# A change to a kernel

A Trainium2 kernel in raw Bass. Each change is traced through the code before it is run; then its result is given, and at the end why.

## The inputs

From the reference program:

~~~python
D_MODEL = 1024
BATCH = 1
SEQ = 256
DEPTH = 1
MOBA_HEADS = 8
MOBA_HEAD_DIM = 64
MOBA_WIDTH = MOBA_HEADS * MOBA_HEAD_DIM
MOBA_ROT_DIM = MOBA_HEAD_DIM // 4
MOBA_BLOCK = 256
MOBA_TOPK = 3
MOBA_Q_CHUNK = 128
MLA_HEADS = 8
MLA_NOPE = 64
MLA_ROPE = 32
MLA_V = 64
MLA_Q_LORA = 384
MLA_KV_LORA = 256
MLA_WIDTH = MLA_HEADS * MLA_V
MLA_Q_BLOCK = 128
ROPE_THETA = 500000.0
D_FF = 4 * D_MODEL
EPS = 1e-6
IN_WIDTH = 3 * MOBA_WIDTH + MLA_Q_LORA + MLA_KV_LORA + MLA_ROPE + 2 * D_MODEL
DEPTH_2 = 2
N_MIXERS = 2
HG_HEADS = 8
HG_DK = D_MODEL // HG_HEADS
HG_DV = D_MODEL // HG_HEADS
HG_KDIM = HG_HEADS * HG_DK
HG_VDIM = HG_HEADS * HG_DV
HG_CHUNK = 64
N_HGRN = (DEPTH_2 + 1) // 2
LRU_WIDTH = D_MODEL
LRU_BLOCKS = 4
LRU_BW = LRU_WIDTH // LRU_BLOCKS
CONV_WIDTH = 4
LRU_C = 8.0
N_LRU = DEPTH_2 // 2
D_FF_2 = ((8 * D_MODEL // 3 + 255) // 256) * 256
_drawn_inputs = setup_inputs
def setup_inputs(seed=0):
    out = dict(first_inputs(seed))
    for name, value in second_inputs(seed + 1).items():
        if name != "x":
            out[name + "_2"] = value
    return out
def setup_inputs(seed=0):
    import zlib
    import numpy as np
    out = dict(_drawn_inputs(seed))
    spreads = {}
    factors = {'b_gate': 8.0,
     'norm_mix_2': 3.044,
     'norm_ffn_2': 4.676,
     'norm_final_2': 8.176,
     'hgrn_lb_2': 8.0,
     'hgrn_norm_2': 7.107,
     'lru_conv_b_2': 14.922,
     'lru_ba_2': 64.0,
     'lru_bx_2': 64.0}
    for name, (base, spread) in spreads.items():
        noise = np.random.default_rng([zlib.crc32(name.encode()), seed]).standard_normal(out[name].shape)
        drawn = base * np.exp(spread * noise) if base else spread * noise
        out[name] = __import__('jax').numpy.asarray(drawn.astype(out[name].dtype))
    for name, factor in factors.items():
        out[name] = (out[name] * factor).astype(out[name].dtype)
    return out
~~~

## The kernel

This version passes the check below. Parts that the changes do not touch are left out, as marked.

~~~python
import numpy as np
import concourse.bass as bass
from concourse import mybir
from contextlib import ExitStack
F32 = mybir.dt.float32
F32R = mybir.dt.float32r
I32 = mybir.dt.int32
U8 = mybir.dt.uint8
ALU = mybir.AluOpType
ACT = mybir.ActivationFunctionType
AX = mybir.AxisListType.X
EPS = 1e-6
# ... lines 13 to 18 left out
R_PRE_MIX, R_POST_MIX, R_PRE_MLP, R_POST_MLP = 0, 1024, 2048, 3072
# ... lines 20 to 74 left out
def lay_chunk(w, key):
    if key[0] == "a":
        _, name, col, width, k, n = key
        return w[name][128 * k:128 * (k + n), col:col + width].reshape(n, 128, width).transpose(1, 0, 2)
    if key[0] == "s":
        _, pairs, kt = key
        return np.concatenate([w[name][:, 128 * f:128 * f + 128].reshape(kt, 128, 128).transpose(1, 0, 2)
                               for name, f in pairs], axis=1)
    if key[0] == "d":
        _, name, j = key
        return w[name][256 * j:256 * j + 256].reshape(2, 128, 1024).transpose(1, 0, 2)
    return np.concatenate([w[name][key[1]].reshape(2, 128, 256).transpose(1, 0, 2)
                           for name in ("lru_wa", "lru_wx")], axis=1)
def program(nc, x_d, pos_d, w_d, cols_d, rows_d, const_d, out_d):
    NRAW, NHL = 3, 4
    chunks = chunk_list()
    offs = np.concatenate([[0], np.cumsum([128 * wd for _, wd in chunks])]).tolist()
    at = {key: i for i, (key, _) in enumerate(chunks)}
    TOK = (slice(0, 128), slice(128, 256))
# ... lines 94 to 97 left out
    def numbered(*keys):
        return {key: n + 1 for n, key in enumerate(keys)}
# ... lines 100 to 104 left out
        return at[("d", name, j)]
    STAGES = ("pre_mlp", "mix0", "ffn0", "mix1", "ffn1")
    FLIP = numbered(*[("mix", t, g) for t in (0, 1) for g in (0, 1)],
                    *[(k, t, 0) for t in (0, 1) for k in ("cq", "ck")],
                    *[(k, t, 0) for t in (0, 1) for k in ("mq", "mk")],
                    *[("lq", t, g) for t in (0, 1) for g in (0, 1)],
                    *[(s, t, g) for s in ("merged", "pre_mlp", "mix0", "heads", "ffn0", "mix1", "ffn1")
                      for t in (0, 1) for g in (0, 1)])
# ... lines 113 to 126 stand in the diff
    POWER = numbered(*keys)
    HALF = numbered("cq", "ck", "q", "k", "vb", "lq0", "lq1", "va", *[("gate", n) for n in range(4)],
                    ("a", 0), ("b", 0), ("a", 1), ("b", 1), "w_out", "pre_mlp", "w_down", "mix0", ("hg", 1), ("hg", 2),
                    ("hg", 3), "hgrn_w_out", "ffn0", "ffn_out0", "mix1", "lru_w_out", "ffn1", "ffn_out1")
    COPY = numbered(*[(k, t) for k in ("cq", "ck", "q", "vb", "lq0", "lq1", "va", "pre_mlp", "mix0")
                      for t in (0, 1)], ("hg1", 0), ("hg1", 1),
                    *[(k, t) for k in ("ffn0", "mix1", "ffn1") for t in (0, 1)])
    RESID = numbered(*[(s, t, c) for s in STAGES + ("final",) for t in (0, 1) for c in (0, 1)])
    POST = numbered(*[(s, t, c) for s in ("pre_mlp", "mix0") for t in (0, 1) for c in (0, 1)])
    TURN = numbered(*[(s, t) for s in ("pre_mlp", "ffn0", "mix1", "ffn1") for t in (0, 1)])
    BC = {k: 16 * n for k, n in numbered("pre_mix", "q_norm", "post_mix", "post_mlp", "h_norm", "final").items()}
    BG = {k: 16 * n for k, n in numbered("b_gate", "pre_mlp", "mix0", "ffn0", "mix1", "ffn1").items()}
    MLPS = (("relu", 16), ("glu0", 11), ("glu1", 11))
    HID = numbered(*[(s, j) for s, n in MLPS for j in range(n)])
    GLU = numbered(*[(s, j) for s, n in MLPS[1:] for j in range(n)])
    SUMMED = numbered(*[("relu", j) for j in range(2, 16)], *[(s, f) for s, n in MLPS[1:] for f in range(2, 2 * n)])
# ... lines 143 to 145 left out
    with ctx:
        def sb(name, shape, dt=F32):
            return ctx.enter_context(nc.sbuf_tensor(name, shape, dt))
        def sem(name):
            return ctx.enter_context(nc.semaphore("s_" + name))
        raw = sb("raw", [128, NRAW, 2048])
        wH = sb("wH", [128, NHL, 2048], F32R)
        wL = sb("wL", [128, NHL, 2048], F32R)
        xr = sb("xr", [128, 2, 1024])
        xn = sb("xn", [128, 2, 1024])
# ... lines 156 to 158 left out
        bc = sb("bc", [128, 1024])
        ident = sb("ident", [128, 128])
        amask = sb("amask", [128, 384])
        hmask = sb("hmask", [128, 8, 128], U8)
# ... lines 163 to 166 left out
        FF = sb("FF", [128, 14848])
        ps = ctx.enter_context(nc.psum_tensor("ps", [128, 8, 512], F32))
        spare_slots = [[nc.alloc_sbuf_tensor_at(f"spare{off}", [128, 2048], F32R, offset=ff_at + 4 * off)[:, :]
                        for off in offs_hl] for offs_hl in ((4096, 9216), (11264, 0))]
        def weight_slot(i):
            if i in SPARE:
                return spare_slots[SPARE[i]]
            return wH[:, ring_slot[i], :], wL[:, ring_slot[i], :]
# ... lines 175 to 181 stand in the diff
        squared, meaned, powered, normed, posted, resid = (
            sem(n) for n in ("squared", "meaned", "powered", "normed", "posted", "resid"))
        act_own, dve_own, pool_own = sem("act_own"), sem("dve_own"), sem("pool_own")
        angle, roped, lat, lat_k, q_turned = (sem(n) for n in ("angle", "roped", "lat", "lat_k", "q_turned"))
        kr_pe, kr_act = sem("kr_pe"), sem("kr_act")
        scored, score_in, maxed, exped, scaled = (sem(n) for n in ("scored", "score_in", "maxed", "exped", "scaled"))
        p_flip, p_in, mixed, o_hi, o_lo = (sem(n) for n in ("p_flip", "p_in", "mixed", "o_hi", "o_lo"))
        gated, gate_done, branch_a, branch_b, merged_done = (
            sem(n) for n in ("gated", "gate_done", "branch_a", "branch_b", "merged"))
        relued, summed, hid_in, hid_hi, hid_lo, glu_sig, glu_mul = (
            sem(n) for n in ("relued", "summed", "hid_in", "hid_hi", "hid_lo", "glu_sig", "glu_mul"))
        bound_act, bound_dve = sem("bound_act"), sem("bound_dve")
        ac_zero, hg_sig, hg_in, leveled, hg_q, hg_k, gathered = (
            sem(n) for n in ("ac_zero", "hg_sig", "hg_in", "leveled", "hg_q", "hg_k", "gathered"))
        g_sig, g_mul, head_out, cross, cross_in, head_sq, head_sum, head_mul, head_norm = (
            sem(n) for n in ("g_sig", "g_mul", "head_out", "cross", "cross_in", "head_sq", "head_sum", "head_mul",
                             "head_norm"))
        y_gelu, conv, u_hi, u_lo, gate_sig, gate_x = (
            sem(n) for n in ("y_gelu", "conv", "u_hi", "u_lo", "gate_sig", "gate_x"))
        tanh_in, exp_in, root_in, fade, decay, scan_out, h_hi, h_lo = (
            sem(n) for n in ("tanh_in", "exp_in", "root_in", "fade", "decay", "scan_out", "h_hi", "h_lo"))
        act = (aH, aL)
        stat = [0]
        def stats(n):
# ... lines 206 to 212 stand in the diff
        lbt, ct = stats(40), stats(48)
        mx, e0, e1, lb, om = (lbt[:, 8 * i:8 * i + 8] for i in range(5))
        nl, z, w1, lw, c4, c8 = (ct[:, 8 * i:8 * i + 8] for i in range(6))
        posi = FF[:, 0:2].bitcast(I32)
        invf = FF[:, 16:40]
# ... lines 218 to 223 stand in the diff
        va = FF[:, 0:1024].rearrange("p (t n) -> p t n", t=2)
        mqT = FF[:, 1024:2048].rearrange("p (k t) -> p k t", k=4)
        mkT = FF[:, 2048:3072].rearrange("p (k t) -> p k t", k=4)
        vb = FF[:, 3072:4096].rearrange("p (t n) -> p t n", t=2)
        gates = FF[:, 4096:8192].rearrange("p (t n) -> p t n", t=2)
        ckr = FF[:, 9152:9728].rearrange("p (t n) -> p t n", t=2)
        rtmp = FF[:, 9728:10752]
        lkT = FF[0:96, 10752:12800].rearrange("p (h t) -> p h t", h=8)
        lqT = FF[0:96, 12800:14848].rearrange("p (h t) -> p h t", h=8)
        qk = xn
        qk4 = qk[:, :, :].rearrange("p t (h d) -> p t h d", d=64)
        lq = xn[:, :, 0:768].rearrange("p t (h d) -> p t h d", d=96)
        kr4 = ckr[:, :, 256:288].unsqueeze(2)
        bgate = xn[:, :, :].rearrange("p t n -> p (t n)")
# ... lines 238 to 241 left out
        at_t = FF[:, 8384:10688]
        sm = [at_t[:, i * 384:(i + 1) * 384] for i in range(3)]
        pT = [at_t[:, 1152 + i * 384:1536 + i * 384] for i in range(2)]
        bc2 = FF[:, 13824:14848]
        merged = xn
        mtmp = FF[:, 0:1024].rearrange("p (t n) -> p t n", t=2)
        hid = [tuple(RR[:, (2 * j + i) * 512:(2 * j + i + 1) * 512].rearrange("p (f t) -> p f t", f=2)
                     for i in range(2)) for j in range(4)]
        htmp = [FF[:, j * 1024:j * 1024 + 1024].rearrange("p (a f t) -> p a f t", a=2, f=2) for j in range(2)]
        pre = [FF[:, 2048 + 512 * j:2560 + 512 * j].rearrange("p (f t) -> p f t", f=2) for j in range(2)]
        glu = [FF[:, 2048 + 1024 * j:3072 + 1024 * j].rearrange("p (f a t) -> p f a t", f=2, a=2) for j in range(2)]
        Q = FF[:, 0:2048].rearrange("p (h t) -> p h t", h=8)
        K = FF[:, 2048:4096].rearrange("p (h t) -> p h t", h=8)
        E0 = FF[:, 4096:6144]
        E1 = FF[:, 6144:7168]
        V = FF[:, 7168:9216].rearrange("p (t n) -> p t n", t=2)
        G = FF[:, 9216:11264].rearrange("p (t n) -> p t n", t=2)
        AC = FF[:, 11264:13312].rearrange("p (h t) -> p h t", h=8)
# ... lines 260 to 264 left out
        def buf(off, width, count):
            return [FF[:, off + 2 * width * i:off + 2 * width * (i + 1)].rearrange("p (f t) -> p f t", f=2)
# ... lines 267 to 289 left out
        def _(e):
            done = [0]
            def load(upto):
                for i in range(done[0], upto):
                    if i >= NRAW:
                        e.wait_ge(hi, i - NRAW + 1)
                        e.wait_ge(lo, i - NRAW + 1)
                    wd = chunks[i][1]
                    e.dma_start(raw[:, i % NRAW, 0:wd], w_d[offs[i]:offs[i + 1]].rearrange("(p n) -> p n", p=128)
                                ).then_inc(raw_in[i % NRAW], 16)
                done[0] = upto
            def row(dst, off, width, done_sem):
# ... lines 302 to 318 stand in the diff
            load(9)
            e.wait_ge(lat, 4)
            row(bc[:, :], R_POST_MIX, 1024, bc_in)
            load(19)
            e.wait_ge(flip_hi, FLIP["lq", 1, 1])
            row(bgate, R_BGATE, 2048, bg_in)
            load(28)
            e.wait_ge(o_lo, 8)
            row(bc2, R_PRE_MLP, 1024, bg_in)
            load(37)
            e.wait_ge(normed, NORM["pre_mlp", 1, 1])
            row(bc2, R_MIX0, 1024, bg_in)
            row(bc[:, :], R_POST_MLP, 1024, bc_in)
            load(69)
            e.wait_ge(normed, NORM["mix0", 1, 1])
            row(bc2, R_FFN0, 1024, bg_in)
            row(bc[:, :], R_HNORM, 1024, bc_in)
            load(89)
            e.wait_ge(normed, NORM["ffn0", 1, 1])
            row(bc2, R_MIX1, 1024, bg_in)
            load(122)
            e.wait_ge(normed, NORM["mix1", 1, 1])
            row(bc2, R_FFN1, 1024, bg_in)
            load(138)
            e.wait_ge(normed, NORM["ffn1", 1, 1])
            row(bc[:, :], R_FINAL, 1024, bc_in)
            load(len(chunks))
            for t in range(2):
                for c in range(2):
                    e.wait_ge(normed, NORM["final", t, c])
                    e.dma_start(out_d[128 * t:128 * t + 128, 512 * c:512 * c + 512],
                                xn[:, t, 512 * c:512 * c + 512]).then_inc(out_done, 16)
            e.wait_ge(out_done, 64)
        @block.gpsimd
        def _(e):
            own = [0]
            def mean_power(key, inv):
                n = 8 if key[0] == "heads" else 1
                out = power[key]
                ss = head_ss[key[1]] if key[0] == "heads" else sum_sq[key]
                own[0] += 1
                e.tensor_scalar(out, ss, inv, EPS, ALU.mult, ALU.add).then_inc(pool_own, 1)
                e.wait_ge(pool_own, own[0])
                minus_half = consts[:, 0:1].to_broadcast([128, n]) if n > 1 else consts[:, 0:1]
                e.tensor_tensor(out, out, minus_half, ALU.pow).then_inc(powered, 1)
# ... lines 364 to 369 stand in the diff
                e.wait_ge(squared, SQUARE["lat", n])
                mean_power(("lat", n), 1.0 / (384 if n < 2 else 256))
            for t in range(2):
                row_power(("post_mix", t))
                row_power(("pre_mlp", t))
            for t in range(2):
                row_power(("post_mlp", t))
                row_power(("mix0", t))
            e.wait_ge(used, a_at("hgrn_w_in", 2048, 512, 8)[1] + 1)
            e.memset(AC, 0.0).then_inc(ac_zero, 1)
            for lev in range(1, 8):
                hs = HS[lev]
                n = 1024 // (2 * hs)
                for g in range(2):
                    e2 = EE[(lev + 1) % 2][g][:, 0:2 * n].rearrange("p (n w) -> p n w", w=2)
                    k2 = FF[:, 2048 + 1024 * g:3072 + 1024 * g].rearrange(
# ... lines 386 to 398 left out
            for t in range(2):
                row_power(("ffn0", t))
            for t in range(2):
                row_power(("mix1", t))
# ... lines 403 to 405 left out
            def lru_decay(n):
                e.wait_ge(fade, n + 1)
                e.tensor_scalar(RG[n], RG[n], -1.0, 1.0, ALU.mult, ALU.add).then_inc(decay, 1)
# ... lines 409 to 418 left out
        def _(e):
            done = [0]
            def split(upto):
                for i in range(done[0], upto):
                    if i in ring_before:
                        e.wait_ge(used, ring_before[i] + 1)
                    e.wait_ge(raw_in[i % NRAW], 16 * (i // NRAW + 1))
                    wd = chunks[i][1]
                    e.activation(weight_slot(i)[0][:, 0:wd], raw[:, i % NRAW, 0:wd], ACT.Copy).then_inc(hi, 1)
                done[0] = upto
            def square(key, out, src, scale=1.0 / 32.0):
                e.activation(out, src, ACT.Square, scale=scale, accum_out=sum_sq[key]).then_inc(squared, 1)
            def from_flip(key, dst, bank, n, width=128):
                _, t, g = key
                e.wait_ge(flip, FLIP[key])
                pv = ps[0:width, bank, 0:128 * n].rearrange("p (k t) -> p k t", t=128)
# ... lines 435 to 452 stand in the diff
            copy(cq[:, 1, :], 1, 384)
            e.wait_ge(angle, 2)
            e.activation(sn, rr, ACT.Sin).then_inc(roped, 1)
            e.activation(cs, ab, ACT.Sin, scale=-1.0, bias=consts[:, 1:2]).then_inc(roped, 1)
            split(6)
            e.wait_ge(half, HALF["ck"])
            copy(ckr[:, 0, :], 2, 288)
            e.wait_ge(used, at["a", "w_in", 1920, 288, 4, 4] + 1)
            copy(ckr[:, 1, :], 3, 288)
            for n, (src, width, g0, name) in enumerate(((cq, 384, 0, "cq"), (cq, 384, 0, "cq"),
                                                        (ckr, 256, 384, "ck"), (ckr, 256, 384, "ck"))):
                e.wait_ge(copied, COPY[name, n % 2])
                square(("lat", n), gates[:, n % 2, g0:g0 + width], src[:, n % 2, 0:width], 1.0)
            split(8)
            e.wait_ge(half, HALF["q"])
            e.wait_ge(flip_lo, FLIP_LO["mix", 1, 1])
# ... lines 469 to 472 left out
            for t in range(2):
                from_flip(("cq", t, 0), cqT, 4 + t, 3)
                from_flip(("ck", t, 0), ckT, 6 + t, 2)
# ... lines 476 to 478 left out
            for g in range(2):
                e.activation(lkT[0:64, 4 * g:4 * g + 4, :].rearrange("p (b h) t -> p b (h t)", b=2),
                             ps[0:64, 4 + 2 * g:6 + 2 * g, :], ACT.Copy).then_inc(k_copied, 1)
            split(13)
            e.wait_ge(half, HALF["vb"])
# ... lines 484 to 489 left out
            for n in range(2):
                split(14 + n)
                e.wait_ge(half, HALF[f"lq{n}"])
# ... lines 493 to 498 left out
            e.wait_ge(half, HALF["va"])
# ... lines 500 to 515 left out
            def probs_in(i):
# ... lines 517 to 519 left out
                e.activation(pT[i % 2], ps[:, 6 + i % 2, 0:384], ACT.Copy).then_inc(p_in, 1)
# ... lines 521 to 547 left out
            def stage_norm(name, post, t, y_done):
# ... lines 549 to 555 left out
                e.wait_ge(resid, RESID[name, t, 0])
                square((name, t, 0), square_out[:, 0:512], xr[:, t, 0:512])
            def stage(name, post, y_done, first, chunk, s0, s1, to_tile):
# ... lines 559 to 570 left out
                e.wait_ge(half, HALF[name])
# ... lines 572 to 575 left out
            def w_out_done(t):
                if t == 0:
                    e.wait_ge(half, HALF["w_out"])
                else:
                    e.wait_ge(used, d_at("w_out", 3) + 1)
            def w_down_done(t):
                if t == 0:
                    e.wait_ge(half, HALF["w_down"])
# ... lines 584 to 588 left out
            for j in range(16):
                r, q = htmp[j % 2][:, 0], htmp[j % 2][:, 1]
                if j < 2:
                    e.wait_ge(turn, TURN["pre_mlp", 1])
# ... lines 593 to 601 left out
                e.activation(hid[j % 4][0], q, ACT.Copy).then_inc(hid_hi, 1)
# ... lines 603 to 629 left out
            for n in range(1, 4):
                b = 2 if n % 2 else 0
                ck = a_at("hgrn_w_in", 2048 + 512 * n, 512, 8)
                split(ck[1] + 4)
                for t in range(2):
                    if t == 0:
                        e.wait_ge(half, HALF["hg", n])
                    else:
                        e.wait_ge(used, ck[1] + 1)
# ... lines 639 to 665 left out
            def gated_mlp(layer, stage_name):
                name = f"glu{layer}"
                for j in range(11):
# ... lines 669 to 683 left out
                    e.activation(hid[j % 4][0], q, ACT.Copy).then_inc(hid_hi, 1)
# ... lines 685 to 688 left out
            stage("ffn0", None, no_wait, "ffn_first0", a_at("ffn_first0", 0, 512, 8)[1], 84, 86,
# ... lines 690 to 692 left out
            stage("mix1", None, no_wait, "lru_w_in", a_at("lru_w_in", 1024, 512, 8)[1], 117, 119,
                  lambda t: xn[:, t, 0:512])
            def lru_split(n):
# ... lines 696 to 698 left out
                e.activation(uP[n % 2][0], UC[n], ACT.Copy).then_inc(u_hi, 1)
# ... lines 700 to 725 left out
            def lru_hidden(n):
# ... lines 727 to 729 left out
                e.activation(hP[n % 3][0], WW[n], ACT.Copy).then_inc(h_hi, 1)
# ... lines 731 to 772 left out
            stage("ffn1", None, no_wait, "ffn_first1", a_at("ffn_first1", 0, 512, 8)[1], 133, 135,
                  lambda t: xn[:, t, 0:512])
# ... lines 775 to 779 left out
        def _(e):
            done, own = [0], [0]
            def split(upto):
                for i in range(done[0], upto):
                    e.wait_ge(hi, i + 1)
                    wd = chunks[i][1]
                    h, l = weight_slot(i)
                    e.tensor_tensor(l[:, 0:wd], raw[:, i % NRAW, 0:wd], h[:, 0:wd].bitcast(F32), ALU.subtract
                                    ).then_inc(lo, 1)
                done[0] = upto
            def linked(instruction):
                own[0] += 1
                instruction.then_inc(dve_own, 1)
            def settle():
                e.wait_ge(dve_own, own[0])
            def low_half(dst, src, high):
                return e.tensor_tensor(dst, src, high.bitcast(F32), ALU.subtract)
            def from_flip(key, dst, bank, n):
                _, t, g = key
                pv = ps[:, bank, 0:128 * n].rearrange("p (k t) -> p k t", t=128)
                ks = slice(4 * g, 4 * g + n)
                e.wait_ge(flip_hi, FLIP[key])
                low_half(dst[1][:, ks, TOK[t]], pv, dst[0][:, ks, TOK[t]]).then_inc(flip_lo, 1)
            def half_row(x, t, c):
                return x[:, t, 512 * c:512 * c + 512]
            def mean(key, t):
# ... lines 806 to 824 stand in the diff
                                ).then_inc(normed, 1)
                e.scalar_tensor_tensor(half_row(xn, t, 1), half_row(xr, t, 1), power[name, t], gain[:, 512:1024],
                                       ALU.mult, ALU.mult).then_inc(normed, 1)
            def table(x, heads, width, start):
                v = x.rearrange("p (t f) -> p t f", t=2)[:, :, start:start + width]
                return v.unsqueeze(2).to_broadcast([128, 2, heads, width])
            def rotate(v1, v2, heads, width, start, tmp, last):
                c, s = table(cs, heads, width, start), table(sn, heads, width, start)
                n = 2 * heads * width
                a, b = (tmp[:, i * n:(i + 1) * n].rearrange("p (t h f) -> p t h f", t=2, h=heads) for i in range(2))
                linked(e.tensor_tensor(a, v1, s, ALU.mult))
                linked(e.tensor_tensor(b, v2, s, ALU.mult))
                settle()
                linked(e.tensor_tensor(v1, v1, c, ALU.mult))
                linked(e.tensor_tensor(v2, v2, c, ALU.mult))
                settle()
                linked(e.tensor_tensor(v1, v1, b, ALU.subtract))
# ... lines 842 to 860 stand in the diff
                linked(e.tensor_scalar(ang[:, 24 * t:24 * t + 24], invf, posf[:, t:t + 1], None, ALU.mult))
            settle()
            linked(e.tensor_scalar(nn, ang, 1.0 / TWO_PI, MAGIC, ALU.mult, ALU.add))
            settle()
            linked(e.tensor_scalar(nn, nn, MAGIC, None, ALU.subtract))
            settle()
            src = ang
            for part in (PI_1, PI_2, PI_3):
                linked(e.scalar_tensor_tensor(rr, nn, -part, src, ALU.mult, ALU.add))
                settle()
                src = rr
            e.tensor_scalar(rr, rr, 3.1415925, -3.1415925, ALU.min, ALU.max).then_inc(angle, 1)
            e.wait_ge(angle, 1)
            e.scalar_tensor_tensor(ab, rr, -1.0, rr, ALU.mult, ALU.max).then_inc(angle, 1)
            split(6)
            e.wait_ge(bc_in, BC["q_norm"])
            for n, (src, width, g0) in enumerate(((cq, 384, 0), (cq, 384, 0), (ckr, 256, 384), (ckr, 256, 384))):
                e.wait_ge(powered, POWER["lat", n])
                s = src[:, n % 2, 0:width]
# ... lines 880 to 885 stand in the diff
            e.tensor_copy(qk[:, 1, 512:1024], ps[:, 3, 0:512]).then_inc(lat_k, 1)
            for t in range(2):
                from_flip(("cq", t, 0), cqT, 4 + t, 3)
                from_flip(("ck", t, 0), ckT, 6 + t, 2)
            e.wait_ge(copied, COPY["q", 1])
            e.wait_ge(lat_k, 2)
            e.wait_ge(roped, 2)
# ... lines 893 to 895 left out
            rotate(kr4[:, :, :, 0:16], kr4[:, :, :, 16:32], 1, 16, 8, FF[:, 10240:10368], q_turned)
            e.wait_ge(copied, COPY["lq1", 1])
            e.wait_ge(q_turned, 2)
            rotate(lq[:, :, :, 64:80], lq[:, :, :, 80:96], 8, 16, 8, FF[:, 9728:10752], q_turned)
            def score_rows(i):
# ... lines 901 to 907 left out
                e.scalar_tensor_tensor(sm[j], ps[:, 4 + i % 2, 0:384], 0.125 if i < 8 else 96 ** -0.5, amask[:, :],
                                       ALU.mult, ALU.add).then_inc(score_in, 1)
# ... lines 910 to 912 left out
            def scale_rows(i):
                j, m = i % 3, head_m[i % 3]
                e.wait_ge(exped, 2 * i + 2)
                linked(e.reciprocal(m[:, 4:6], m[:, 2:4]))
                settle()
                e.tensor_scalar(sm[j][:, 0:128], sm[j][:, 0:128], m[:, 4:5], None, ALU.mult).then_inc(scaled, 1)
                e.tensor_scalar(sm[j][:, 128:384], sm[j][:, 128:384], m[:, 5:6], None, ALU.mult).then_inc(scaled, 1)
            def gate_rows(n, t):
                if t == 0:
                    e.wait_ge(half, HALF["gate", n])
# ... lines 923 to 927 left out
                e.tensor_tensor(gates[:, t, s], ps[:, 2 + t, :], bgate[:, s], ALU.add).then_inc(gated, 1)
# ... lines 929 to 952 left out
            def merge(n, t):
                d = merged[:, t, 512 * n:512 * n + 512]
                if t == 0:
                    e.wait_ge(half, HALF["a", n])
# ... lines 957 to 962 left out
                if t == 0:
                    e.wait_ge(half, HALF["b", n])
# ... lines 965 to 970 left out
                e.tensor_tensor(d, d, mtmp[:, t, :], ALU.add).then_inc(merged_done, 1)
# ... lines 972 to 982 left out
            def stage_rows(name, t, y_done):
                for c in range(2):
# ... lines 985 to 988 left out
                    e.tensor_tensor(half_row(xr, t, c), ps[:, 2 * t + c, :], half_row(xr, t, c), ALU.add
                                    ).then_inc(resid, 1)
            def stage_rows_post(name, post, t, s0):
# ... lines 992 to 994 left out
                if t == 0:
                    e.wait_ge(bc_in, BC[post])
# ... lines 997 to 1000 left out
                e.wait_ge(squared, SQUARE[post, t, 1])
                mean(post, t)
                with_gain(1)
                e.wait_ge(powered, POWER[post, t])
                for c in range(2):
                    e.wait_ge(posted, POST[name, t, c])
                    e.scalar_tensor_tensor(half_row(xr, t, c), half_row(xn, t, c), power[post, t],
                                           half_row(xr, t, c), ALU.mult, ALU.add).then_inc(resid, 1)
# ... lines 1009 to 1021 left out
            def out_done_wait(name, j):
                def wait(t):
                    if t == 0:
                        e.wait_ge(half, HALF[name])
# ... lines 1026 to 1029 left out
            def lower_bounds(piece):
                l0, l1 = cols[:, C_LB0:C_LB0 + 8], cols[:, C_LB1:C_LB1 + 8]
                lam = cols[:, C_LAM:C_LAM + 8]
                if piece == 0:
                    linked(e.tensor_tensor(mx, l0, l1, ALU.max))
                    settle()
                    e.tensor_tensor(e0, l0, mx, ALU.subtract).then_inc(bound_dve, 1)
                    e.tensor_tensor(e1, l1, mx, ALU.subtract).then_inc(bound_dve, 1)
# ... lines 1038 to 1046 left out
                elif piece == 2:
                    e.wait_ge(bound_act, 2)
                    e.tensor_scalar(w1, z, 1.0, None, ALU.add).then_inc(bound_dve, 1)
# ... lines 1050 to 1071 left out
            for j in range(16):
# ... lines 1073 to 1076 left out
                else:
# ... lines 1078 to 1081 left out
                    e.tensor_reduce(pre[j % 2], both_halves(b), AX, ALU.add).then_inc(summed, 1)
# ... lines 1083 to 1096 left out
            for h in range(8):
# ... lines 1098 to 1103 left out
                e.tensor_scalar(E[:, h, :], E[:, h, :], om[:, c], lb[:, c], ALU.mult, ALU.add).then_inc(hg_in, 1)
# ... lines 1105 to 1138 left out
            def g_rows(n, t):
# ... lines 1140 to 1142 left out
                if n == 2 and t == 0:
                    e.wait_ge(bc_in, BC["h_norm"])
                e.wait_ge(g_mul, 4 * (n - 2) + 2 * t + 1)
                e.tensor_tensor(d, d, bc[:, 512 * n - 1024:512 * n - 512], ALU.mult).then_inc(g_mul, 1)
# ... lines 1147 to 1157 left out
            def heads(t):
# ... lines 1159 to 1161 left out
                e.tensor_reduce(head_ss[t], v, AX, ALU.add).then_inc(head_sum, 1)
# ... lines 1163 to 1167 left out
                e.wait_ge(powered, POWER["heads", t])
# ... lines 1169 to 1180 left out
            def gated_mlp(layer):
                name = f"glu{layer}"
                def add_halves(j, f):
                    b = wide_bank(f)
                    e.wait_ge(used, pair_at(f"ffn_in{layer}", f, 22 + f) + 1)
                    e.tensor_reduce(glu[j % 2][:, f % 2], both_halves(b), AX, ALU.add).then_inc(summed, 1)
# ... lines 1187 to 1208 left out
            stage("ffn0", None, out_done_wait("hgrn_w_out", 3), 84)
            gated_mlp(0)
            split(115)
            stage("mix1", None, out_done_wait("ffn_out0", 10), 117)
            def lru_conv(n):
                if n < 2:
                    e.wait_ge(turn, TURN["mix1", 1])
# ... lines 1216 to 1218 left out
                for back in range(4):
                    if back:
                        settle()
                    for c in range(2):
# ... lines 1223 to 1230 left out
                        else:
                            e.scalar_tensor_tensor(d, v, wc, d, ALU.mult, ALU.add).then_inc(conv, 1)
# ... lines 1233 to 1237 left out
            def lru_fade(n):
                e.wait_ge(exp_in, 2 * n + 2)
                e.scalar_tensor_tensor(flat(RG[n]), flat(QQ[n]), 1.0, flat(VV[n]), ALU.add, ALU.mult).then_inc(fade, 1)
# ... lines 1241 to 1299 left out
            e.wait_ge(bc_in, BC["final"])
# ... lines 1301 to 1304 left out
        def _(e):
            def weights(i):
                e.wait_ge(hi, i + 1)
                e.wait_ge(lo, i + 1)
                return weight_slot(i)
            def held(i):
                return weight_slot(i)
# ... lines 1312 to 1315 left out
            def a_part(w, width, lhs, t, k, j0, j1, kt, bank):
                h, l = w
                for j in range(j0, j1):
                    c = slice(j * width, (j + 1) * width)
                    last = mm3(ps[:, bank, 0:width], (lhs[0][:, k + j, TOK[t]], lhs[1][:, k + j, TOK[t]]),
                               (h[:, c], l[:, c]), k + j == 0, k + j == kt - 1)
                return last
            def s_part(i, rhs, outs, kt=8):
                h, l = weights(i)
                for n, out in enumerate(outs):
                    for k in range(kt):
                        c = slice((kt * n + k) * 128, (kt * n + k + 1) * 128)
                        last = mm3(out, (h[:, c], l[:, c]), (rhs[0][:, k, :], rhs[1][:, k, :]), k == 0, k == kt - 1)
                last.then_inc(used, 1)
            def wide_part(i, banks):
                h, l = weights(i)
                for n, b in enumerate(banks):
                    cs = [slice((8 * n + k) * 128, (8 * n + k + 1) * 128) for k in range(8)]
# ... lines 1334 to 1339 left out
            def d_part(w, t, lhs, f0, first, last):
                h, l = w
                for f, c in ((0, 0), (1, 0), (0, 1), (1, 1)) if last else ((0, 0), (0, 1), (1, 0), (1, 1)):
                    s = slice(1024 * f + 512 * c, 1024 * f + 512 * c + 512)
# ... lines 1344 to 1347 left out
                return end
            def flips(src, n, bank, width=128):
                for j in range(n):
                    last = e.transpose(ps[0:width, bank, 128 * j:128 * j + 128], src(j), ident[:, :])
                last.then_inc(flip, 1)
            def flipped(name, t, g=1, low=True):
                e.wait_ge(flip_hi, FLIP[name, t, g])
                if low:
# ... lines 1356 to 1373 stand in the diff
            def a_tile(ck, width, lhs, kt, bank, free=None):
                for t in range(2):
                    if free is not None:
                        free(t)
                    for n, i in enumerate(ck):
                        w = held(i) if t else weights(i)
                        last = a_part(w, width, lhs, t, 4 * n, 0, min(4, kt - 4 * n), kt, bank + t)
                        if t:
                            last.then_inc(used, 1)
                        elif i == ck[-1]:
                            last.then_inc(half, 1)
# ... lines 1385 to 1388 left out
            a_tile(a_at("w_in", 512, 512, 8), 512, act, 8, 2, copied_free("ck"))
            for t in range(2):
                e.wait_ge(lat, t + 1)
                flips(lambda j: cq[:, t, 128 * j:128 * j + 128], 3, 4 + t)
                e.wait_ge(lat, t + 3)
                flips(lambda j: ckr[:, t, 128 * j:128 * j + 128], 2, 6 + t)
            flipped("ck", 1, 0)
# ... lines 1396 to 1405 left out
            for t in range(2):
                flips(lambda j: qk[:, t, 128 * j:128 * j + 128], 4, 4 + t)
                flips(lambda j: qk[:, t, 512 + 128 * j:640 + 128 * j], 4, 6 + t)
# ... lines 1409 to 1448 left out
            def mix(i):
# ... lines 1450 to 1462 left out
            def gate_piece(f):
# ... lines 1464 to 1474 left out
                elif c:
                    last.then_inc(half, 1)
# ... lines 1477 to 1487 left out
            def branch(name, n, t, bank):
                i = at["a", f"w_branch_{name}", 512 * n, 512, 0, 4]
                last = a_part(held(i) if t else weights(i), 512, oT["ab".index(name)], t, 0, 0, 4, 4, bank)
                last.then_inc(used if t else half, 1)
# ... lines 1492 to 1515 left out
            def project(name, source, amid):
# ... lines 1517 to 1520 left out
                d_part(weights(d_at(name, 3)), 0, act, 6, False, True).then_inc(half, 1)
            project("w_out", "merged", lambda: flip_merged(1))
            def stage(name, first, rest, late=2):
                ck = a_at(*first)
                def turn_rows(t):
                    for g in range(2):
                        e.wait_ge(normed, NORM[name, t, g])
# ... lines 1528 to 1535 left out
                a_part(held(ck[1]), 512, act, 0, 4, late, 4, 8, 6).then_inc(half, 1)
                flipped(name, 1)
                a_part(held(ck[0]), 512, act, 1, 0, 0, 4, 8, 7).then_inc(used, 1)
                a_part(held(ck[1]), 512, act, 1, 4, 0, 4, 8, 7).then_inc(used, 1)
            def projected(name, source):
                def rest(beside):
                    flipped(source, 1)
                    for j in range(4):
                        if j == 3:
                            beside()
                        d_part(held(d_at(name, j)), 1, act, 2 * j, j == 0, j == 3).then_inc(used, 1)
                return rest
            def down_last(name, mlp, n):
# ... lines 1549 to 1553 left out
                last.then_inc(half, 1)
                def rest(beside):
                    for j in range(n - 4, n):
                        if j == n - 1:
                            beside()
                        d_part(held(d_at(name, j)), 1, hid[j % 4], 0, False, j == n - 1).then_inc(used, 1)
# ... lines 1560 to 1573 left out
            for j in range(16):
                n = j + 2
                if n < 16:
                    if n == 3:
                        e.wait_ge(copied, COPY["pre_mlp", 1])
# ... lines 1579 to 1583 left out
                if 0 < j < 13:
                    if j == 1:
                        e.wait_ge(posted, POST["pre_mlp", 1, 1])
                        e.wait_ge(squared, SQUARE["post_mix", 1, 1])
# ... lines 1588 to 1591 left out
            for h in range(8):
                if h in (2, 3):
                    e.wait_ge(copied, COPY["mix0", h - 2])
# ... lines 1595 to 1616 left out
            def hg_piece(f):
# ... lines 1618 to 1620 left out
                if c == 0:
                    if n < 3:
                        e.wait_ge(posted, POST["mix0", 1, 1])
                        e.wait_ge(squared, SQUARE["post_mlp", 1, 1])
# ... lines 1625 to 1629 left out
                elif c:
                    last.then_inc(half, 1)
# ... lines 1632 to 1670 left out
            def gated_mlp(layer, stage_name):
# ... lines 1672 to 1674 left out
                for j in range(1, 11):
# ... lines 1676 to 1682 left out
                    if j < 8:
                        if j == 1:
                            e.wait_ge(resid, RESID[stage_name, 1, 1])
# ... lines 1686 to 1692 left out
            def lru_gate(n):
# ... lines 1694 to 1698 left out
                if n == 0:
                    e.wait_ge(copied, COPY["mix1", 1])
# ... lines 1701 to 1719 left out
            e.wait_ge(resid, RESID["mix1", 1, 1])
# ... lines 1721 to 1742 left out
            lru_down(3, 0).then_inc(half, 1)
# ... lines 1744 to 1751 left out
def kernel(**inputs):
# ... lines 1753 to 1789 left out
    mask = np.zeros((128, 8, 128), np.float32)
# ... lines 1791 to 1807 left out
~~~

## The check

Each version is built for the chip and then run in the instruction-level simulator with its race detector on. The run must end, and the outputs must be finite and agree with the reference within bounds. A version can fail by a data race, a semaphore race, a deadlock, NaN or inf, wrong values, a read of memory that it has not written, or a refusal by the build. The simulator fills memory that was never written with NaN and refuses most reads of bytes that still belong to an earlier tile.

## Change 1, to the kernel above

~~~diff
--- before.py
+++ after.py
@@ -113,14 +113,14 @@
     FLIP_LO = numbered(*[k for k in FLIP if k[0] not in ("mq", "mk", "lq")])
     NORM = numbered(*[(s, t, c) for s in ("mix",) + STAGES + ("final",) for t in (0, 1) for c in (0, 1)])
     def norm_order(*ends):
-        return [key for s, post in (("pre_mlp", "post_mix"), ("mix0", "post_mlp"), ("ffn0", None), ("mix1", None),
+        return [key for s, post in (("mix", None), ("pre_mlp", "post_mix"), ("mix0", "post_mlp"), ("ffn0", None), ("mix1", None),
                                     ("ffn1", None), ("final", None))
                 for t in (0, 1) for key in [(k, t) + end for k in ((post, s) if post else (s,)) for end in ends]]
     LAT = [("lat", n) for n in range(4)]
-    SQUARE = numbered(("mix", 0), ("mix", 1), *LAT, *[key for key in norm_order((0,), (1,))
-                                                     if key[2] == 0 or key[0].startswith("post")])
+    keys = [key for key in norm_order((0,), (1,)) if key[2] == 0 or key[0].startswith("post")]
+    SQUARE = numbered(*keys[0:2], *LAT, *keys[2:])
     FIRST = numbered(*[(s, t) for s in STAGES + ("final",) for t in (0, 1)])
-    MEAN = numbered(("mix", 0), ("mix", 1), *norm_order(()))
+    MEAN = numbered(*norm_order(()))
     keys = list(MEAN)
     keys[2:2] = LAT
     keys[keys.index(("ffn0", 0)):keys.index(("ffn0", 0))] = [("heads", 0), ("heads", 1)]
@@ -175,7 +175,9 @@
         raw_in = [sem(f"raw{n}") for n in range(NRAW)]
         x_in = [sem("x0"), sem("x1")]
         id_in, small_in, bc_in, bg_in, out_done = sem("id"), sem("in"), sem("bc"), sem("bg"), sem("out")
+        mask_in, warm_in = sem("mask"), sem("warm")
         hi, lo, used = sem("hi"), sem("lo"), sem("used")
+        part_hi, part_lo = sem("part_hi"), sem("part_lo")
         flip, half, turn = sem("flip"), sem("half"), sem("turn")
         first_cols = sem("first_cols")
         flip_hi, flip_lo, copied, k_copied = sem("flip_hi"), sem("flip_lo"), sem("copied"), sem("k_copied")
@@ -206,7 +208,7 @@
             stat[0] += n
             assert stat[0] <= 256
             return st[:, stat[0] - n:stat[0]]
-        sum_sq = {key: stats(1) for key in [("mix", 0), ("mix", 1)] + LAT + norm_order((0,), (1,))}
+        sum_sq = {key: stats(1) for key in LAT + norm_order((0,), (1,))}
         power = {key: stats(8 if key[0] == "heads" else 1) for key in POWER}
         head_ss = [stats(8) for _ in range(2)]
         head_m = [stats(6) for _ in range(3)]
@@ -218,6 +220,7 @@
         mtmp0 = FF[:, 3072:4096]
         posf, ang, nn, rr, ab = (FF[:, 48:50], FF[:, 64:112], FF[:, 128:176], FF[:, 192:240], FF[:, 256:304])
         square_out = FF[:, 6144:7168]
+        warm = FF[:, 13312:13440]
         rope = FF[:, 8256:8352]
         sn, cs = rope[:, 0:48], rope[:, 48:96]
         cq = FF[:, 8384:9152].rearrange("p (t n) -> p t n", t=2)
@@ -302,17 +305,15 @@
                 e.dma_start(dst, rows_d[off:off + width].partition_broadcast(128)).then_inc(done_sem, 16)
             xv = x_d.rearrange("(t p) n -> t p n", p=128)
             e.dma_start(xr[:, 0, :], xv[0]).then_inc(x_in[0], 16)
-            row(bc[:, :], R_PRE_MIX, 1024, bc_in)
             e.dma_start(ident[:, :], const_d[:, 0:128]).then_inc(id_in, 16)
-            load(1)
-            e.dma_start(xr[:, 1, :], xv[1]).then_inc(x_in[1], 16)
             load(2)
             e.dma_start(posi, pos_d).then_inc(small_in, 16)
             e.dma_start(invf, const_d[:, 512:536]).then_inc(small_in, 16)
-            e.dma_start(mtmp0, const_d[:, 536:1560]).then_inc(small_in, 16)
             load(3)
             e.dma_start(amask[:, :], const_d[:, 128:512]).then_inc(small_in, 16)
             e.dma_start(cols[:, :], cols_d).then_inc(small_in, 16)
+            load(6)
+            e.dma_start(mtmp0, const_d[:, 536:1560]).then_inc(mask_in, 16)
             load(7)
             e.wait_ge(normed, NORM["mix", 1, 1])
             row(bc[:, 0:640], R_QN, 640, bc_in)
@@ -364,6 +365,7 @@
             def row_power(key):
                 e.wait_ge(meaned, MEAN[key])
                 e.tensor_tensor(power[key], power[key], consts[:, 0:1], ALU.pow).then_inc(powered, 1)
+            e.memset(warm, 0.0).then_inc(warm_in, 1)
             for t in range(2):
                 row_power(("mix", t))
             for n in range(4):
@@ -435,18 +437,29 @@
                 e.activation(dst[0][:, 4 * g:4 * g + n, TOK[t]], pv, ACT.Copy).then_inc(flip_hi, 1)
             def copy(dst, bank, width):
                 e.activation(dst, ps[:, bank, 0:width], ACT.Copy).then_inc(copied, 1)
+            e.dma_start(bc[:, :], rows_d[R_PRE_MIX:R_PRE_MIX + 1024].partition_broadcast(128)).then_inc(bc_in, 16)
+            e.dma_start(xr[:, 1, :], x_d[128:256, :]).then_inc(x_in[1], 16)
             e.wait_ge(dve_own, 2)
             e.activation(consts[:, 2:3], consts[:, 1:2], ACT.Square).then_inc(act_own, 1)
+            def split_first(i, part):
+                c = slice(768 * part, 768 * part + 768)
+                e.wait_ge(raw_in[i], 16)
+                e.activation(wH[:, i, c], raw[:, i, c], ACT.Copy).then_inc(hi if part else part_hi, 1)
+                done[0] = i + part
             e.wait_ge(x_in[0], 16)
-            square(("mix", 0), square_out, xr[:, 0, :])
+            square(("mix", 0, 0), square_out[:, 0:512], xr[:, 0, 0:512])
+            split_first(0, 0)
             from_flip(("mix", 0, 0), act, 4, 4)
+            split_first(0, 1)
             from_flip(("mix", 0, 1), act, 5, 4)
-            split(1)
+            split_first(1, 0)
             e.wait_ge(x_in[1], 16)
-            square(("mix", 1), square_out, xr[:, 1, :])
-            split(4)
+            square(("mix", 1, 0), square_out, xr[:, 1, :])
+            split_first(1, 1)
+            split(3)
             from_flip(("mix", 1, 0), act, 6, 4)
             from_flip(("mix", 1, 1), act, 7, 4)
+            split(4)
             e.wait_ge(half, HALF["cq"])
             copy(cq[:, 0, :], 0, 384)
             e.wait_ge(used, at["a", "w_in", 1536, 384, 4, 4] + 1)
@@ -806,19 +819,17 @@
                 e.tensor_scalar(power[key, t], sum_sq[key, t, 0], sum_sq[key, t, 1], EPS, ALU.add, ALU.add
                                 ).then_inc(meaned, 1)
             def norm_rows(name, t, gain):
+                x = half_row(xr, t, 1)
+                if name != "mix":
+                    e.wait_ge(resid, RESID[name, t, 1])
+                linked(e.scalar_tensor_tensor(square_out[:, 512:1024], x, 1.0 / 1024, x, ALU.mult, ALU.mult,
+                                              accum_out=sum_sq[name, t, 1]))
+                settle()
+                e.wait_ge(squared, SQUARE[name, t, 0])
+                mean(name, t)
                 if name == "mix":
-                    linked(e.tensor_tensor(half_row(xn, t, 0), half_row(xr, t, 0), gain[:, 0:512], ALU.mult))
-                    e.wait_ge(squared, SQUARE[name, t])
-                    e.tensor_scalar(power[name, t], sum_sq[name, t], EPS, None, ALU.add).then_inc(meaned, 1)
-                else:
-                    e.wait_ge(resid, RESID[name, t, 1])
-                    x = half_row(xr, t, 1)
-                    linked(e.scalar_tensor_tensor(square_out[:, 512:1024], x, 1.0 / 1024, x, ALU.mult, ALU.mult,
-                                                  accum_out=sum_sq[name, t, 1]))
-                    settle()
-                    e.wait_ge(squared, SQUARE[name, t, 0])
-                    mean(name, t)
-                    linked(e.tensor_tensor(half_row(xn, t, 0), half_row(xr, t, 0), gain[:, 0:512], ALU.mult))
+                    e.wait_ge(bc_in, BC["pre_mix"])
+                linked(e.tensor_tensor(half_row(xn, t, 0), half_row(xr, t, 0), gain[:, 0:512], ALU.mult))
                 settle()
                 e.wait_ge(powered, POWER[name, t])
                 e.tensor_scalar(half_row(xn, t, 0), half_row(xn, t, 0), power[name, t], None, ALU.mult
@@ -842,19 +853,31 @@
                 e.tensor_tensor(v2, v2, a, ALU.add).then_inc(last, 1)
             linked(e.memset(consts[:, 0:1], -0.5))
             linked(e.memset(consts[:, 1:2], float(np.pi / 2)))
-            e.wait_ge(bc_in, BC["pre_mix"])
+            def split_first(i, part):
+                c = slice(768 * part, 768 * part + 768)
+                e.wait_ge(hi if part else part_hi, i + 1)
+                e.tensor_tensor(wL[:, i, c], raw[:, i, c], wH[:, i, c].bitcast(F32), ALU.subtract
+                                ).then_inc(lo if part else part_lo, 1)
+                done[0] = i + part
             e.wait_ge(x_in[0], 16)
             norm_rows("mix", 0, bc)
+            split_first(0, 0)
             from_flip(("mix", 0, 0), act, 4, 4)
+            split_first(0, 1)
             from_flip(("mix", 0, 1), act, 5, 4)
-            split(1)
+            split_first(1, 0)
+            e.wait_ge(squared, SQUARE["mix", 1, 0])
+            e.tensor_scalar(power["mix", 1], sum_sq["mix", 1, 0], EPS, None, ALU.add).then_inc(meaned, 1)
+            split_first(1, 1)
             e.wait_ge(x_in[1], 16)
-            norm_rows("mix", 1, bc)
-            split(4)
+            e.wait_ge(powered, POWER["mix", 1])
+            for c in range(2):
+                e.scalar_tensor_tensor(half_row(xn, 1, c), half_row(xr, 1, c), power["mix", 1],
+                                       bc[:, 512 * c:512 * c + 512], ALU.mult, ALU.mult).then_inc(normed, 1)
             from_flip(("mix", 1, 0), act, 6, 4)
             from_flip(("mix", 1, 1), act, 7, 4)
-            e.wait_ge(small_in, 80)
-            linked(e.tensor_copy(hmask[:, :, :].rearrange("p l t -> p (l t)"), mtmp0))
+            split(4)
+            e.wait_ge(small_in, 64)
             linked(e.tensor_copy(posf, posi))
             settle()
             for t in range(2):
@@ -880,6 +903,8 @@
                 e.scalar_tensor_tensor(s, s, power["lat", n], bc[:, g0:g0 + width], ALU.mult, ALU.mult
                                        ).then_inc(lat, 1)
             split(10)
+            e.wait_ge(mask_in, 16)
+            e.tensor_copy(hmask[:, :, :].rearrange("p l t -> p (l t)"), mtmp0)
             e.wait_ge(half, HALF["k"])
             e.tensor_copy(qk[:, 0, 512:1024], ps[:, 2, 0:512]).then_inc(lat_k, 1)
             e.wait_ge(used, at["a", "w_in", 512, 512, 4, 4] + 1)
@@ -1356,18 +1381,27 @@
                     e.wait_ge(flip_lo, FLIP_LO[name, t, g])
             def xn_rows(t, g):
                 return lambda j: xn[:, t, 512 * g + 128 * j:512 * g + 128 * j + 128]
+            e.wait_ge(warm_in, 1)
+            for _ in range(16):
+                e.matmul(ps[:, 0, 0:128], warm, warm, start=True, stop=True)
             ck = a_at("w_in", 1536, 384, 8)
+            def turn_first(t):
+                for g in range(2):
+                    e.wait_ge(normed, NORM["mix", t, g])
+                    flips(xn_rows(t, g), 4, 4 + 2 * t + g)
             e.wait_ge(id_in, 16)
-            for g in range(2):
-                e.wait_ge(normed, NORM["mix", 0, g])
-                flips(xn_rows(0, g), 4, 4 + g)
-            flipped("mix", 0)
-            a_part(weights(ck[0]), 384, act, 0, 0, 0, 4, 8, 0)
-            a_part(weights(ck[1]), 384, act, 0, 4, 0, 2, 8, 0)
-            for g in range(2):
-                e.wait_ge(normed, NORM["mix", 1, g])
-                flips(xn_rows(1, g), 4, 6 + g)
-            a_part(held(ck[1]), 384, act, 0, 4, 2, 4, 8, 0).then_inc(half, 1)
+            turn_first(0)
+            for i in ck:
+                flipped("mix", 0, i)
+                e.wait_ge(part_hi, i + 1)
+                e.wait_ge(part_lo, i + 1)
+                a_part(held(i), 384, act, 0, 4 * i, 0, 2, 8, 0)
+                weights(i)
+                if i == 1:
+                    a_part(held(i), 384, act, 0, 4, 2, 3, 8, 0)
+                    turn_first(1)
+                last = a_part(held(i), 384, act, 0, 4 * i, 2 + i, 4, 8, 0)
+            last.then_inc(half, 1)
             flipped("mix", 1)
             a_part(held(ck[0]), 384, act, 1, 0, 0, 4, 8, 1).then_inc(used, 1)
             a_part(held(ck[1]), 384, act, 1, 4, 0, 4, 8, 1).then_inc(used, 1)
~~~

### Trace

1. Hunks in order.
- Tables: `norm_order` gains ("mix", None); SQUARE, MEAN and `sum_sq` keys derive from it.
- Semaphores added: `mask_in`, `warm_in`, `part_hi`, `part_lo`.
- `warm` = FF[:, 13312:13440].
- SP: bc pre_mix row and x row 1 leave; `mtmp0` DMA moves after `load(6)` onto `mask_in`, so `small_in` counts four DMAs.
- Pool: memset of `warm`.
- ACT: two DMAs; chunks 0 and 1 split in halves of 768; squares of x rows (512 and 1024 wide).
- DVE: `norm_rows` unified; row 1 normalised directly; split halves; `small_in` 64; `hmask` copy moved after `split(10)`.
- PE: 16 warm matmuls in bank 0; first tile interleaved by weight halves; transposes in banks 4 to 7.

2. Do the numbered tables match issue order? `norm_order((0,),(1,))` starts (mix,0,0),(mix,0,1),(mix,1,0),(mix,1,1). The filter keeps (mix,0,0),(mix,1,0), so `keys[0:2]` are these, numbers 1 and 2; LAT takes 3 to 6. ACT increments `squared` for mix 0, mix 1, then lat: the same order. `norm_order(())` passes one empty tuple, so MEAN begins (mix,0)=1, (mix,1)=2. POWER inserts LAT at 2, and Pool runs mix 0, mix 1, lat 0..3. The counts agree.

3. Stats columns: `sum_sq` is 4 LAT plus 36 (mix 4, pre_mlp 8, mix0 8, ffn0, mix1, ffn1, final 4 each) = 40. `power` is 18 + 4 + 16 = 38. `head_ss` 16, `head_m` 18, lbt and ct 88. The total is 200 of the asserted 256, growth of 2.

4. Values of the mix norm. Row 0: ACT squares x/32 over columns 0:512 and DVE accumulates x*x/1024 over 512:1024; `mean` adds both and EPS. Row 1: `square(("mix", 1, 0), square_out, xr[:, 1, :])` covers 1024 columns with scale 1/32, and `tensor_scalar(... EPS, None, ALU.add)` needs no second half. `sum_sq[mix,1,1]` is never read for mix. Row 1 output is (x*power)*gain in both halves, as required.

5. Does `square_out` collide? DVE writes FF 6656:7168 in `norm_rows("mix", 0)`, and ACT later writes all of 6144:7168. DVE's write is settled before `normed` 1; PE transposes wait on it; ACT's `from_flip(("mix", 0, 0))` waits for `flip` before the second square. Ordered. The first ACT square touches only 0:512, disjoint from DVE's half.

6. Same-engine reads on DVE. The accumulator is followed by `settle()` before `mean`; the gain multiply is followed by `settle()` before the in-place scaling. The Trainium skill says a same-engine read after write needs that semaphore, and both are present. For row 1, `power` returns from Pool through `powered` 2.

7. bc and x row 1. ACT's DMA raises `bc_in` to 16 = BC["pre_mix"]; DVE waits for it before the first `gain` read, and the row 1 read follows on the same engine. SP overwrites bc only after `normed` 4, and those increments follow the reads. `bc_in` therefore has no two increments in flight. `x_in[1]` has one DMA; ACT and DVE each wait for 16. A DMA issued from ACT is legal.

8. Split halves. Chunk width is 4*384 = 1536 = 2*768. ACT sequence: (0,0) part_hi 1, (0,1) hi 1, (1,0) part_hi 2, (1,1) hi 2, then `split(3)` starts at done = 2. DVE waits part_hi 1, hi 1, part_hi 2, hi 2, and increments part_lo/lo likewise; its `done` is 2, and `split(4)` does chunks 2 and 3. Direct use of `wH[:, i, c]` needs ring_slot 0 and 1 to be slots 0 and 1; that line is left out.

9. Raw slot reuse: chunk 3 overwrites raw slot 0 after hi >= 1 and lo >= 1. The half-0 reads signal only `part_hi`/`part_lo`. ACT and DVE queues are strict FIFO per the Trainium skill's PSUM page, and the half-1 completion comes behind half 0. Completion of an earlier elementwise read is also implied in `rotate`, where the final increment stands for the linked v1 write. No overtaking is found.

10. PE loop, ck = [0, 1] (first chunks).
- i=0: `flipped("mix", 0, 0)`, part waits 1, j 0..1 (columns 0:768, exactly part 0), `weights(0)`, j 2..3.
- i=1: `flipped(...,1)`, part waits 2, k=4, j 0..1; `weights(1)`; j 2; `turn_first(1)`; then range 3..4, j=3 with stop at k+j = 7.

All eight k are done once; start is only at 0. The transposes between go to banks 6 and 7, so bank 0's written bits survive. `last.then_inc(half, 1)` is the single increment.

11. Deadlock? PE's `turn_first(1)` needs `normed` 3, which DVE gives after `split_first(1, 1)`, needing hi 2; ACT gives that after `from_flip(("mix",0,1))` and x row 1. PE's `flip` 2 precedes both. ACT's `split(3)` needs only raw_in[2] 16, loaded without waits. ACT's `from_flip(("mix",1,0))` waits for `flip` 3. DVE's `split(4)` needs hi 4, which ACT gives after `from_flip(mix,1,1)`; chunk 3's load needs hi 1, lo 1. SP's `load(6)` needs hi 3, lo 3, and `load(7)` needs 4: both come from that DVE split. No cycle.

12. `small_in`: posi, invf, amask, cols = 64, matching the wait, so posf, invf and amask are covered. Any other waiter for 80 would be in left-out lines; none is printed.

13. `mtmp0` (FF 3072:4096) now stays live until after `split(10)`. Who writes those bytes? `vb` occupies the same range. ACT copies it only after `split(13)` and HALF["vb"]. PE's v tile comes after `flipped("ck", 1, 0)`, and DVE gives that `flip_lo` only after the `hmask` copy; the lines of the v tile itself are left out. `mask_in` has one DMA and one wait of 16. The unlinked `hmask` write is followed by DVE increments of `lat_k` long before the HGRN phase.

14. Warm matmuls: Pool writes 128 columns, PE waits `warm_in` 1, operands are fp32 SBUF, output is 128 columns of bank 0 with start=True. Bank 0 is next written by PE itself with start, and first read by ACT after `half`. lqT reuses 13312 much later, behind transposes on PE. No uninitialised read or bank conflict.

15. Weighing: no printed line yields a fault. The riskiest new access is the late read of `mtmp0` by the `hmask` copy against the `vb` write; DVE's order (copy after `split(10)`, before `lat_k` and the ck `flip_lo`) closes it as far as the lines show. The forecast is that the version should pass.

Verdict before the run: it passes the check (chance of passing: 86 in 100).

### Result

The version passed the check.

## Why change 1 passed

A near version failed with a data race:

~~~text
RaceCondition: Single-core race (core 0)
READ(xr) without proper synchronization with prior op WRITE(xr) which is DVE instruction #222, but this READ is only synchronized with DVE instructions through #220.
Prior Instruction I-2268 : DVE TensorScalarPtr wait:S[s_posted]>=2 out=[dt.float32@xr_set+512:[[2048, 128], [1, 512]]] in=[dt.float32@xn_set+512:[[2048, 128], [1, 512]], dt.float32@st_set+46:[[256, 128], [1, 1]], dt.float32@xr_set+512:[[2048, 128], [1, 512]]] op0=AluOpType.mult reverse0=False op1=AluOpType.add reverse1=False apply_transpose=False is_tensor_scalar_addr=False is_scalar_tensor_tensor=True is_tensor_tensor_scan=False negate_second_output=False  update:S[s_resid]++1
[cut]
~~~

From that version to this one (the hunks that bear on the fault; 4 others are left out):

~~~diff
--- before.py
+++ after.py
@@ -817,6 +819,8 @@
                 e.tensor_scalar(power[key, t], sum_sq[key, t, 0], sum_sq[key, t, 1], EPS, ALU.add, ALU.add
                                 ).then_inc(meaned, 1)
-            def norm_rows(name, t, gain, beside=None):
+            def norm_rows(name, t, gain):
                 x = half_row(xr, t, 1)
+                if name != "mix":
+                    e.wait_ge(resid, RESID[name, t, 1])
                 linked(e.scalar_tensor_tensor(square_out[:, 512:1024], x, 1.0 / 1024, x, ALU.mult, ALU.mult,
                                               accum_out=sum_sq[name, t, 1]))
~~~

The easiest place to break was the merged `norm_rows`, which now serves "mix" and every later stage. For later stages, its first accumulate reads `half_row(xr, t, 1)`, which DVE has just written in the residual update. The printed version keeps `if name != "mix": e.wait_ge(resid, RESID[name, t, 1])` before that read. For "mix" no such write exists; `xr` comes by DMA, guarded by `x_in`.

The near version lacked these two lines. Its message names I-2268, a DVE write of `xr_set+512` that waits `s_posted>=2` and increments `s_resid`. This is the update in `stage_rows_post` for "pre_mlp", t=0, c=1, since POST["pre_mlp",0,1] is 2. The scalar `st_set+46` is power["post_mix",0]: 40 `sum_sq` columns, then two mix and four lat powers. The reader is not printed; it is likely the accumulate at the head of `norm_rows`, synchronized only through DVE #220, not #222. The deciding rule is in the message and in the Trainium skill: DVE program order alone does not make a same-engine read after write safe. The kernel before the change held the same wait in its `else` branch. The printed signature also loses its `beside` parameter; the four hunks left out cannot be checked here.

On a chip. No chip run of this version is shown, and a pass in the simulator leaves that open.

The trace in hindsight. The forecast was right, but no step tests the place the near version broke. Step 1 says only "`norm_rows` unified", step 6 checks the statistic and `xn` but not `xr`, and step 15 names `mtmp0` against `vb` as the riskiest access. The `resid` wait was never quoted.

One slip: step 11, "both come from that DVE split", holds for `lo` 3 and 4 only; `hi` 3 and 4 come from ACT's `split(3)` and `split(4)`. The absence of a cycle is unaffected.

Step 2's order and step 3's 40 columns recount correctly and agree with `st_set+46`. Steps 8, 12 and 13 rested partly on left-out lines (`ring_slot`, other `small_in` waiters, the v tile); the pass settles those doubts for the simulator only.

To carry over. When two branches of a DVE helper are merged, list every wait of each branch and check that the first read of a tensor DVE itself just wrote still has its semaphore wait, for each caller.
